# A change to a kernel

A Trainium2 kernel in Tile. Each change is traced through the code before it is run; then its result is given, and at the end why.

## The inputs

From the reference program:

~~~python
D_MODEL = 2048
BATCH = 1
SEQ = 256
DEPTH = 1
HEAD_DIM = 128
N_HEADS_A = 8
N_HEADS_B = 8
D_A = N_HEADS_A * HEAD_DIM
D_B = N_HEADS_B * HEAD_DIM
D_MIX = D_A + D_B
IDX_HEADS = 16
IDX_DIM = 64
DSA_TOPK_MAX = 256
MOBA_BLOCK = 256
MOBA_TOPK_MAX = 3
DSA_Q_CHUNK = 64
MOBA_Q_CHUNK = 16
RMS_EPS = 1e-6
NEG_INF = -1e30
COL_WIDTHS = [D_A, D_A, D_A, D_A,
              IDX_HEADS * IDX_DIM, IDX_DIM, IDX_HEADS,
              D_B, D_B, D_B, D_B]
D_IN = sum(COL_WIDTHS)
COL_SPLITS = [int(s) for s in np.cumsum(COL_WIDTHS)[:-1]]
CHUNK = 64
N_META = 16
D_ATTN = D_MODEL // 2
ATTN_HEADS = D_ATTN // HEAD_DIM
POOL_WINDOWS = (2, 4, 8, 16)
N_POOL_GROUPS = len(POOL_WINDOWS)
D_POOL = D_MODEL // 2
POOL_GROUP_DIM = D_POOL // N_POOL_GROUPS
D_FF = 11 * D_MODEL // 4
CONV_WIDTH = 3
Q_BLOCK = 128
EPS = 1e-6
SPLIT_SIZES = (D_ATTN, D_ATTN, D_ATTN, ATTN_HEADS, D_POOL, D_MODEL, D_MODEL)
SPLIT_IDX = tuple(int(i) for i in np.cumsum(SPLIT_SIZES)[:-1])
def setup_inputs(seed=0):
    out = dict(first_inputs(seed))
    for name, value in second_inputs(seed + 1).items():
        if name != "x":
            out[name + "_2"] = value
    return out
def setup_inputs(seed=0):
    import zlib
    import numpy as np
    out = dict(_drawn_inputs(seed))
    spreads = {}
    factors = {'b_ada': 5.698,
     'g_norm': 4.213,
     'q_norm_a': 8.0,
     'k_norm_a': 8.0,
     'k_norm_idx': 5.832,
     'q_norm_b': 8.0,
     'k_norm_b': 8.0,
     'mix_pre_g_2': 3.045,
     'mix_post_g_2': 13.31,
     'ffn_pre_g_2': 9.49,
     'ffn_conv_b_2': 10.053,
     'ffn_post_g_2': 20.787}
    for name, (base, spread) in spreads.items():
        noise = np.random.default_rng([zlib.crc32(name.encode()), seed]).standard_normal(out[name].shape)
        drawn = base * np.exp(spread * noise) if base else spread * noise
        out[name] = __import__('jax').numpy.asarray(drawn.astype(out[name].dtype))
    for name, factor in factors.items():
        out[name] = (out[name] * factor).astype(out[name].dtype)
    return out
~~~

## The kernel

This version passes the check below. Parts that the changes do not touch are left out, as marked.

~~~python
from contextlib import ExitStack
import numpy as np
import concourse.bass as bass
import concourse.bacc as bacc
import concourse.tile as tile
from concourse import mybir
from concourse._compat import with_exitstack
from concourse.bass_utils import run_bass_kernel_spmd
F32 = mybir.dt.float32
F32R = mybir.dt.float32r
BF16 = mybir.dt.bfloat16
AF = mybir.ActivationFunctionType
ALU = mybir.AluOpType
AX = mybir.AxisListType
PSUM = bass.MemoryType.PSUM
RAW, HI, LO, PAIRS = 8, 4, 4, 44
P = 128
D = 2048
KC = D // P
T = 256
NM = 16
TM = T + NM
Q0 = NM - 2
TQ = TM - Q0
H = 8
IH, ID = 16, 64
TOPK = 64
EPS = 1e-6
FF = 11 * D // 4
NFF = FF // P
NHALF = 2
FH = NFF // NHALF
KS = (3, 4, 4, 5)
KGROUPS = tuple((sum(KS[:j]), n) for j, n in enumerate(KS))
BIG = 1e33
NEG = -1e30
GONE = -3e38
SLOPES = [2.0 ** -(i + 1) for i in range(H)]
WINDOWS = (2, 4, 8, 16)
TMB = [("ka", 1024), ("qa", 0), ("va", 2048), ("kb", 6224), ("qb", 5200)]
C_ZA, C_QI, C_KI, C_VB, C_ZB = 3072, 4096, 5120, 7248, 8272
VEC = {}
def _vec_layout():
    at = 0
    for name, n in (("bada", 48), ("gnorm", 16), ("qna", 1), ("kna", 1), ("kni", 1), ("qnb", 1), ("knb", 1),
                    ("pre", 16), ("bq", 8), ("bk", 8), ("bv", 8), ("bf", 1), ("bu", 8), ("bga", 16), ("bgp", 16),
                    ("psc", 8), ("post", 16), ("fpre", 16), ("cw", 3 * 88), ("cb", 88)):
        VEC[name] = (at, n)
        at += n
    return at
NVEC = _vec_layout()
def pack(inp):
# ... lines 53 to 59 left out
    def fm(w):
        k, n = w.shape
        t = w.reshape(k // 1024, 8, P, n // P, P)
        return t.transpose(3, 0, 2, 1, 4).reshape(n // P, k // 1024, P, 1024)
    def tk(w):
        k, n = w.shape
        return w.reshape(k // P, P, n // 512, 512).transpose(2, 0, 1, 3)
# ... lines 67 to 88 left out
    vec = np.zeros((P, NVEC), f)
    def put(name, v):
        at, n = VEC[name]
        v = np.asarray(v)
        if v.shape[0] % P == 0:
            vec[:, at:at + n] = v.reshape(n, P).T
        else:
            vec[:v.shape[0], at] = v
    put("bada", a["b_ada"][0])
    put("gnorm", a["g_norm"][0])
    put("qna", a["q_norm_a"][0])
    put("kna", a["k_norm_a"][0])
    put("kni", np.concatenate([a["k_norm_idx"][0]] * 2))
    put("qnb", a["q_norm_b"][0])
# ... lines 103 to 115 left out
    put("cb", a["ffn_conv_b_2"][0])
    out["cT"] = a["c"][0].reshape(KC, P).T
    out["vec"] = vec
    return {k: np.ascontiguousarray(v) for k, v in out.items()}
@with_exitstack
def tile_hybrid_layers(ctx: ExitStack, tc: tile.TileContext, i: dict, out: bass.AP, dbg=None):
    nc = tc.nc
    dbg = dbg or (lambda *a: None)
    cp = ctx.enter_context(tc.tile_pool(name="const", bufs=1))
    wp = ctx.enter_context(tc.tile_pool(name="weights", bufs=1))
    up = ctx.enter_context(tc.tile_pool(name="pairs", bufs=PAIRS))
    sp = ctx.enter_context(tc.tile_pool(name="small", bufs=2))
    pm = ctx.enter_context(tc.tile_pool(name="pm", bufs=4, space=PSUM))
    pS = ctx.enter_context(tc.tile_pool(name="ps", bufs=2, space=PSUM))
    pT = ctx.enter_context(tc.tile_pool(name="pt", bufs=2, space=PSUM))
    keep = tc.keep_in_program_order
    def pair(name, shape=(P, 2, TM), dt=F32):
        return up.tile(list(shape), dt, name=name, tag="pair")
    def bank(name, f=2):
        return pair(name, (P, f, 512 // f))
    def tmp(name):
        return sp.tile([P, TM], F32, name=name, tag="tmp", bufs=4)
    def big(name):
        return sp.tile([P, 432], F32, name=name, tag="big", bufs=4)
    def ps_mm():
        return pm.tile([P, 512], F32, name="mm", tag="mm")
    def ps_s():
        return pS.tile([P, 512], F32, name="sc", tag="s")
    def ps_t():
        return pT.tile([P, 512], F32, name="tp", tag="t")
    def wraw(src, n=1024):
        r_ = wp.tile([P, 1024], F32, name="wr", tag="wr", bufs=RAW)
        d = r_[:, :n]
        if len(src.shape) == 3:
            d = d.rearrange("p (a b) -> p a b", a=src.shape[1])
        nc.sync.dma_start(d, src)
        return r_
    def wload(src, n=1024):
        r_ = wraw(src, n)
        h = wp.tile([P, 1024], F32R, name="wh", tag="wh", bufs=HI)
        lo = wp.tile([P, 1024], F32R, name="wl", tag="wl", bufs=LO)
        nc.scalar.copy(h[:, :n], r_[:, :n])
        nc.vector.tensor_tensor(lo[:, :n], r_[:, :n], h[:, :n].bitcast(F32), op=ALU.subtract)
        return h, lo
    def act_pair():
        t = pair("ap", dt=F32R)
        return t[:, 0, :], t[:, 1, :]
    def split(src, n):
        h, lo = act_pair()
        nc.scalar.copy(h[:, :n], src)
        nc.vector.tensor_tensor(lo[:, :n], src, h[:, :n].bitcast(F32), op=ALU.subtract)
        return h, lo
    def split_scaled(src, col, n):
        h, lo = act_pair()
        nc.scalar.activation(h[:, :n], src, AF.Copy, scale=col)
        nc.vector.scalar_tensor_tensor(lo[:, :n], src, col, h[:, :n].bitcast(F32), op0=ALU.mult, op1=ALU.subtract)
        return h, lo
    def mm3(ps, l, r_, start, stop):
        if len(l) == 1 or len(r_) == 1:
            nc.tensor.matmul(ps, l[-1], r_[-1], start=start, stop=stop)
            return
        nc.tensor.matmul(ps, l[0], r_[0], start=start, stop=False)
        nc.tensor.matmul(ps, l[0], r_[1], start=False, stop=False)
        nc.tensor.matmul(ps, l[1], r_[0], start=False, stop=stop)
    def cut(t, s):
        return tuple(x[:, s] for x in t)
    def fm_chunk(tiles, acts, n, first=0, m=P, off=0):
        ps = ps_mm()
        total = sum(t[1] for t in tiles)
        at = 0
        for src, nk in tiles:
            w = wload(src, nk * m)
            for j in range(nk):
                mm3(ps[:m, :n], cut(w, slice(j * m, (j + 1) * m)), cut(acts[first + at], slice(off, off + n)),
                    at == 0, at == total - 1)
                at += 1
        return ps
    def square(src, n):
        q = tmp("sq")[:, :n]
        nc.scalar.activation(q, src, AF.Square)
        return q
    def sumsq_add(ssum, src, n, first):
        if first:
            nc.scalar.activation(ssum[:, :n], src, AF.Square)
        else:
            nc.vector.tensor_tensor(ssum[:, :n], ssum[:, :n], square(src, n), op=ALU.add)
    def hold_clock(src, n):
        ps = ps_mm()
        for _ in range(n):
            nc.tensor.matmul(ps[:, :src.shape[-1]], ones, src, start=True, stop=True)
    def rsqrt_of(parts, count, n, ps=None, warm=0):
        ps = (ps_t() if ps is None else ps)[:, :n]
        for j, q in enumerate(parts):
            nc.tensor.matmul(ps, ones, q[:, :n], start=j == 0, stop=j == count - 1)
        y = sp.tile([P, TM], F32, name="rinv", tag="rinv", bufs=2)[:, :n]
        v_ = tmp("rv")[:, :n]
        t = tmp("rt")[:, :n]
        nc.scalar.activation(t, ps, AF.Ln, bias=eps, scale=1.0 / D)
        nc.scalar.activation(y, t, AF.Exp, scale=-0.5)
        nc.vector.tensor_scalar(v_, ps, 1.0 / D, EPS, op0=ALU.mult, op1=ALU.add)
        if warm:
            hold_clock(v_, warm)
        nc.vector.tensor_tensor(t, y, y, op=ALU.mult)
        nc.vector.scalar_tensor_tensor(t, t, -0.5, v_, op0=ALU.mult, op1=ALU.mult)
        nc.vector.scalar_tensor_tensor(y, t, 1.5, y, op0=ALU.add, op1=ALU.mult)
        return y
    def warm_ln():
        tc.keep_in_program_order(nc.scalar.preload_act_table_set("natural_log_exp_and_others"))
    def ssum_tile():
        return sp.tile([P, TM], F32, name="ss", tag="ss", bufs=2)
    r = cp.tile([P, KC, TM], F32, name="r")
    vec = cp.tile([P, NVEC], F32, name="vec")
    sc = cp.tile([P, 2, KC], F32, name="sc")
    nc.scalar.preload_act_table_set("exp_and_others")
    nc.sync.dma_start(sc[:, 0, :], i["cT"])
    nc.gpsimd.dma_start(vec, i["vec"])
    def v(name, j=0, n=1):
        at = VEC[name][0] + j
        return vec[:, at:at + n]
    ones = cp.tile([P, P], F32, name="ones")
    nc.vector.memset(ones, 1.0)
    eps = cp.tile([P, 1], F32, name="eps")
    nc.vector.memset(eps, EPS)
    ident = cp.tile([P, P], F32, name="ident")
    nc.gpsimd.memset(ident, 1.0)
    nc.gpsimd.affine_select(ident, ident, pattern=[[-1, P]], compare_op=ALU.is_equal, fill=0.0, base=0, channel_multiplier=1)
    ps = ps_t()
    for _ in range(8):
        nc.tensor.matmul(ps[:, :P], ones, ones, start=True, stop=True)
    nc.scalar.activation(sc[:, 1, :], sc[:, 0, :], AF.Tanh, scale=0.5)
    nc.vector.scalar_tensor_tensor(sc[:, 1, :], sc[:, 1, :], 1.0, sc[:, 0, :], op0=ALU.add, op1=ALU.mult)
    cB = cp.tile([P, 2, 1024], F32, name="cB")
    for j in range(4):
        ps = ps_mm()
        for q in range(4):
            k = 4 * j + q
            nc.tensor.matmul(ps[:, q * P:q * P + P], sc[:, 1, k:k + 1].to_broadcast([P, P]), ident, start=True, stop=True)
        nc.vector.tensor_scalar(cB[:, j // 2, (j % 2) * 512:(j % 2) * 512 + 512], ps, 0.5, None, op0=ALU.mult)
    neghalf = cp.tile([P, 16], F32, name="neghalf")
    nc.gpsimd.memset(neghalf, -0.5)
    HALF = (slice(0, 128), slice(128, 384))
    dist = pair("dist", (P, 384))
    for b, s in enumerate(HALF):
        n = s.stop - s.start
        nc.gpsimd.iota(dist[:, s], pattern=[[-1, n]], base=128 * b, channel_multiplier=1, allow_small_or_imprecise_dtypes=True)
        nc.gpsimd.affine_select(dist[:, s], dist[:, s], pattern=[[-1, n]], compare_op=ALU.is_ge, fill=BIG, base=128 * b, channel_multiplier=1)
    mod = cp.tile([P, 48], F32, name="mod")
    mpart = cp.tile([P, 48, 3], F32, name="mpart")
    qg = cp.tile([P, 2], F32, name="qg")
    nc.gpsimd.tensor_scalar(mpart[:, :, 2], v("bada", 0, 48), 0.0, None, op0=ALU.add)
    nc.gpsimd.tensor_scalar(mpart[:, 16:32, 2], mpart[:, 16:32, 2], 1.0, None, op0=ALU.add)
    nc.vector.tensor_scalar(qg[:, 0:1], v("qna"), P ** -0.5, None, op0=ALU.mult)
    nc.vector.tensor_scalar(qg[:, 1:2], v("qnb"), P ** -0.5, None, op0=ALU.mult)
    junk = [pair("junk", (P, 1024), BF16) for _ in range(2)]
    def ada(col):
        for hf in range(2):
            w = wraw(i["wada"][col, hf])
            nc.vector.tensor_tensor_reduce(junk[hf], w, cB[:, hf, :], 1.0, 0.0, op0=ALU.mult, op1=ALU.add,
                                           accum_out=mpart[:, col, hf:hf + 1])
    def mod_sum(c0, n):
        nc.vector.tensor_reduce(mod[:, c0:c0 + n], mpart[:, c0:c0 + n, :], axis=AX.X, op=ALU.add)
    hA = {}
    RINV = [None]
    def make_h(k):
        mod_sum(k, 1)
        mod_sum(16 + k, 1)
        x = tmp("xh")[:, :T]
        nc.vector.scalar_tensor_tensor(x, r[:, k, NM:], v("gnorm", k), RINV[0], op0=ALU.mult, op1=ALU.mult)
        h, lo = act_pair()
        nc.scalar.activation(h[:, :T], x, AF.Identity, scale=mod[:, 16 + k:17 + k], bias=mod[:, k:k + 1])
        nc.scalar.activation(x, x, AF.Identity, scale=mod[:, 16 + k:17 + k], bias=mod[:, k:k + 1])
        nc.vector.tensor_tensor(lo[:, :T], x, h[:, :T].bitcast(F32), op=ALU.subtract)
        hA[k] = (h, lo)
    NG = len(KGROUPS)
    acc = {}
    def acc_add(key, ps, g):
        if g == 0 or key in resident:
            acc[key] = bank("acc")
            nc.scalar.copy(acc[key].rearrange("p a b -> p (a b)"), ps)
        else:
            d = acc[key].rearrange("p a b -> p (a b)")
            nc.vector.tensor_tensor(d, ps, d, op=ALU.add)
    early = {}
    def k_tiles(src, k0, n):
        k = k0
        while k < k0 + n:
            m = min(2, k0 + n - k)
            yield [(k + j, j * 512) for j in range(m)], early.pop((id(src), k), None) or w_at(src, k, m)
            k += m
    def w_at(src, k, m):
        return wload(src[k:k + m].rearrange("a p f -> p a f"), m * 512)
    resident = {("ka", b, hf): None for b in range(2) for hf in range(2)}
    def tm_block(g, nm, b, src, k0, n):
        keys = [(nm, b, hf) for hf in range(2)]
        pss = []
        for hf, key in enumerate(keys):
            if key in resident:
                if g == 0:
                    resident[key] = ps_s() if hf == 0 else ps_t()
                pss.append(resident[key])
            else:
                pss.append(ps_mm())
        for ks, w in k_tiles(src, k0, n):
            for k, o in ks:
                for hf in range(2):
                    first = k == (0 if keys[hf] in resident else k0)
                    last = k == (KC if keys[hf] in resident else k0 + n) - 1
                    mm3(pss[hf], cut(hA[k], slice(hf * 128, hf * 128 + 128)), cut(w, slice(o, o + 512)), first, last)
        for hf, key in enumerate(keys):
            if key not in resident or g == NG - 1:
                acc_add(key, pss[hf], g)
    def fq_block(g, b, src, k0, n):
        ws = list(k_tiles(src, k0, n))
        for j in range(2):
            ps = ps_mm()
            for f in (2 * j, 2 * j + 1):
                for ks, w in ws:
                    for k, o in ks:
                        mm3(ps[:, (f % 2) * T:(f % 2) * T + T], cut(w, slice(o + f * P, o + f * P + P)), cut(hA[k], slice(0, T)),
                            k == k0, k == k0 + n - 1)
            acc_add(("qi", 2 * b + j), ps, g)
    def ki_block():
        ps = fm_chunk([(i["w1i"][0], 8), (i["w1i"][1], 8)], hA, T, m=ID + IH)
        t = tmp("ki")
        nc.scalar.copy(t[:ID + IH, :T], ps[:ID + IH, :T])
        tp = ps_mm()
        for hf in range(2):
            nc.tensor.transpose(tp[:, hf * 128:hf * 128 + ID + IH], t[:ID + IH, hf * 128:hf * 128 + 128], ident[:ID + IH, :ID + IH])
        return [tp[:, hf * 128:hf * 128 + ID + IH] for hf in range(2)]
    def merge(a, b):
        done = 0
        for n, f in enumerate(a):
            want = (n + 1) * len(b) // len(a)
            while done < want:
                b[done]()
                done += 1
            f()
    def group_steps(g):
        k0, n = KGROUPS[g]
        st = [lambda b=b: fq_block(g, b, w1q[b], k0, n) for b in range(2)]
        tm = [lambda b=b: tm_block(g, TMB[b // 2][0], b % 2, i["w1t"][b], k0, n) for b in range(10)]
        return st + tm
    def ada_steps(g):
        def last(k):
            ada(16 + k)
            make_h(k)
        k0, n = KGROUPS[g]
        return [f for k in range(k0, k0 + n) for f in (lambda k=k: ada(k), lambda k=k: last(k))]
    w1q = [i["w1q"][b] for b in range(2)]
    for j in range(4):
        nc.sync.dma_start(r[:, 4 * j:4 * j + 4, NM:], i["xT"][:, 4 * j:4 * j + 4, :])
    warm_ln()
    RINV[0] = rsqrt_of((square(r[:, k, NM:], T) for k in range(KC)), KC, T)
    st = ada_steps(0)
    for f in st[:-1]:
        f()
    early[id(w1q[0]), 0] = w_at(w1q[0], 0, 2)
    st[-1]()
    for g in range(NG - 1):
        merge(group_steps(g), ada_steps(g + 1))
        if g == 0:
            keep(nc.sync.dma_start(r[:, :, :NM], i["metaT"]))
    steps = group_steps(NG - 1)
    kiw = ki_block()
    kq = pair("kq", (P, 2, 2, ID))
    wix = sp.tile([P, 2, IH], F32, name="wix", bufs=1)
    kss = sp.tile([P, 2], F32, name="kss", bufs=1)
    krs = sp.tile([P, 2], F32, name="krs", bufs=1)
    for hf in range(2):
        sqt = tmp("sq")
        nc.scalar.activation(sqt[:, :ID], kiw[hf][:, :ID], AF.Square, accum_out=kss[:, hf:hf + 1])
        nc.scalar.activation(wix[:, hf, :], kiw[hf][:, ID:ID + IH], AF.Copy, scale=IH ** -0.5)
    nc.vector.tensor_scalar(kss, kss, 1.0 / ID, EPS, op0=ALU.mult, op1=ALU.add)
    nc.gpsimd.tensor_tensor(krs, kss, neghalf[:, :2], op=ALU.pow)
    for hf in range(2):
        for j in range(2):
            nc.vector.tensor_scalar(kq[:, hf, j, :], kiw[hf][:, :ID], krs[:, hf:hf + 1], None, op0=ALU.mult)
    kiT = pair("kiT", (P, T))
    def ki_transpose():
        tp = ps_t()
        for hf in range(2):
            nc.tensor.transpose(tp[:, hf * 128:hf * 128 + 128], kq[:, hf].rearrange("p a b -> p (a b)"), ident)
        nc.scalar.activation(kiT, tp[:, :T], AF.Copy, scale=v("kni"))
    score = pair("score", (P, 384))
    def index_head(hh):
        b = ID * (hh % 2)
        ch = hh // 2
        qt = acc["qi", ch // 2][b:b + ID, ch % 2, :]
        L = ps_s()
        nc.tensor.matmul(L[:, 0:128], qt[:, 0:128], kiT[b:b + ID, 0:128], start=True, stop=True)
        nc.tensor.matmul(L[:, 128:384], qt[:, 128:256], kiT[b:b + ID, :], start=True, stop=True)
        rl = big("rl")
        nc.scalar.activation(rl[:, :384], L[:, :384], AF.Relu, scale=ID ** -0.5)
        for hf, s in enumerate(HALF):
            w = wix[:, hf, hh:hh + 1]
            if hh == 0:
                nc.vector.tensor_scalar(score[:, s], rl[:, s], w, None, op0=ALU.mult)
            else:
                nc.vector.scalar_tensor_tensor(score[:, s], rl[:, s], w, score[:, s], op0=ALU.mult, op1=ALU.add)
    distm = pair("distm", (P, 384))
    m8 = sp.tile([P, 2, 8], F32, name="m8", bufs=1)
    def topk_start():
        for b, s in enumerate(HALF):
            nc.gpsimd.affine_select(score[:, s], score[:, s], pattern=[[-1, s.stop - s.start]], compare_op=ALU.is_ge, fill=NEG,
                                    base=128 * b, channel_multiplier=1)
    def topk_round():
        for hf, s in enumerate(HALF):
            nc.vector.max(m8[:, hf, :], score[:, s])
            nc.vector.match_replace(score[:, s], m8[:, hf, :], score[:, s], GONE)
    def topk_end():
        nc.vector.tensor_scalar(distm, score, -2e38, BIG, op0=ALU.is_gt, op1=ALU.mult)
        nc.vector.tensor_tensor(distm, distm, dist, op=ALU.add)
    heads = {}
    def head_norm(key, gain):
        nss = sp.tile([P, 16], F32, name="nss", bufs=2)
        nrs = sp.tile([P, 16], F32, name="nrs", bufs=2)
        for blk in range(2):
            for f in range(2):
                a = acc[key, blk, f].rearrange("p a b -> p (a b)")
                for h in range(4):
                    sqt = tmp("sq")
                    at = blk * 8 + f * 4 + h
                    nc.scalar.activation(sqt[:, :P], a[:, h * P:h * P + P], AF.Square, accum_out=nss[:, at:at + 1])
        nc.vector.tensor_scalar(nss, nss, 1.0 / P, EPS, op0=ALU.mult, op1=ALU.add)
        nc.gpsimd.tensor_tensor(nrs, nss, neghalf, op=ALU.pow)
        for blk in range(2):
            av = [acc[key, blk, f].rearrange("p a b -> p (a b)").rearrange("p (h d) -> p h d", h=4) for f in range(2)]
            for f in range(2):
                at = blk * 8 + f * 4
                nc.vector.tensor_tensor(av[f], av[f], nrs[:, at:at + 4, None].to_broadcast([P, 4, P]), op=ALU.mult)
            for pr in range(2):
                t = ps_t()
                for h in range(2):
                    for f in range(2):
                        nc.tensor.transpose(t[:, h * T + f * 128:h * T + f * 128 + 128], av[f][:, 2 * pr + h, :], ident)
                d = bank("hT")
                nc.scalar.activation(d.rearrange("p a b -> p (a b)"), t, AF.Copy, scale=gain)
                heads[key, 4 * blk + 2 * pr] = d[:, 0, :]
                heads[key, 4 * blk + 2 * pr + 1] = d[:, 1, :]
    gate_cols = list(range(32, 48))
    def next_gate():
        if gate_cols:
            ada(gate_cols.pop(0))
    for s_ in steps[:4]:
        s_()
    ki_transpose()
    blocks = steps[4:]
    ih = 0
    for b in range(8):
        blocks[b]()
        for _ in range(4):
            if ih < IH:
                index_head(ih)
                ih += 1
        if b < 5:
            next_gate()
        if b == 3:
            topk_start()
        if 4 <= b < 8:
            topk_round()
            topk_round()
        if b == 0:
            head_norm("ka", v("kna"))
        if b == 2:
            head_norm("qa", qg[:, 0:1])
        if b == 6:
            head_norm("kb", v("knb"))
    topk_end()
    head_norm("qb", qg[:, 1:2])
    zt = {}
    def silu2(z, src):
        n = src.shape[-1]
        t = bank("th").rearrange("p a b -> p (a b)")[:, :n]
        nc.scalar.activation(t, src, AF.Tanh, scale=0.5)
        nc.vector.scalar_tensor_tensor(z, t, 1.0, src, op0=ALU.add, op1=ALU.mult)
    def z_chunk(zi):
        ps = fm_chunk([(i["w1z"][zi, 0], 8), (i["w1z"][zi, 1], 8)], hA, T)
        if zi % 2 == 0:
            zt[zi // 2] = bank("z")
        silu2(zt[zi // 2][:, zi % 2, :], ps[:, :T])
    yA = {}
    def attn1(hh, qk, kk, vk, bias, at):
        q, k = heads[qk, hh], heads[kk, hh]
        va = [acc[vk, hh // 4, f].rearrange("p a b -> p (a b)")[:, (hh % 4) * P:(hh % 4) * P + P] for f in range(2)]
        S = ps_s()
        nc.tensor.matmul(S[:, 0:128], q[:, 0:128], k[:, 0:128], start=True, stop=True)
        nc.tensor.matmul(S[:, 128:384], q[:, 128:256], k, start=True, stop=True)
        bt = sp.tile([P, 384], F32, name="bt", tag="bt", bufs=2)
        nc.scalar.activation(bt, bias, AF.Copy, scale=-SLOPES[hh])
        ns, p = big("ns"), big("p")
        mx = sp.tile([P, 3], F32, name="mx", tag="mx", bufs=3)
        sm = sp.tile([P, 3], F32, name="sm", tag="sm", bufs=3)
        rs = sp.tile([P, 3], F32, name="rs", tag="rs", bufs=3)
        for hf, s in enumerate(HALF):
            nc.vector.tensor_tensor_reduce(ns[:, s], S[:, s], bt[:, s], -1.0, 3e38,
                                           op0=ALU.add, op1=ALU.min, accum_out=mx[:, hf:hf + 1])
        for hf, s in enumerate(HALF):
            nc.scalar.activation(p[:, s], ns[:, s], AF.Exp, scale=-1.0, bias=mx[:, hf:hf + 1], accum_out=sm[:, hf:hf + 1])
        nc.vector.reciprocal(rs[:, :2], sm[:, :2])
        for hf, s in enumerate(HALF):
            nc.vector.tensor_scalar(p[:, s], p[:, s], rs[:, hf:hf + 1], None, op0=ALU.mult)
        t = ps_t()
        for j in range(3):
            nc.tensor.transpose(t[:, j * 128:j * 128 + 128], p[:, j * 128:j * 128 + 128], ident)
        pt = big("pt")
        nc.scalar.copy(pt[:, :384], t[:, :384])
        y = ps_t()
        nc.tensor.matmul(y[:, 0:128], va[0], pt[:, 0:128], start=True, stop=True)
        nc.tensor.matmul(y[:, 128:256], va[0], pt[:, 128:256], start=True, stop=False)
        nc.tensor.matmul(y[:, 128:256], va[1], pt[:, 256:384], start=False, stop=True)
        z = zt[at // 2][:, at % 2, :]
        nc.vector.scalar_tensor_tensor(z, y[:, :T], 0.5, z, op0=ALU.mult, op1=ALU.mult)
        yA[at] = split(z, T)
    for zi in range(8):
        z_chunk(zi)
    for b in range(2):
        pss = [ps_mm() for _ in range(2)]
        for a, (ks, w) in enumerate(k_tiles(i["w1v"][b], 0, KC)):
            for k, o in ks:
                for hf in range(2):
                    mm3(pss[hf], cut(hA[k], slice(hf * 128, hf * 128 + 128)), cut(w, slice(o, o + 512)), k == 0, k == KC - 1)
            if a % 2 == 1:
                hh = b * 4 + a // 2
                attn1(hh, "qa", "ka", "va", distm, hh)
            next_gate()
        for hf in range(2):
            acc_add(("vb", b, hf), pss[hf], 0)
    for zi in range(8):
        z_chunk(8 + zi)
        next_gate()
        if zi:
            attn1(zi - 1, "qb", "kb", "vb", dist, 7 + zi)
    while gate_cols:
        next_gate()
    mod_sum(32, 16)
    rg = {}
    ss = ssum_tile()
    for part in range(2):
        for f in range(KC):
            ps = fm_chunk([(i["wout"][f, part], 8)], yA, T, first=8 * part)
            nc.vector.scalar_tensor_tensor(r[:, f, NM:], ps[:, :T], mod[:, 32 + f:33 + f], r[:, f, NM:],
                                           op0=ALU.mult, op1=ALU.add)
            if part == 0 and f == 0:
                attn1(7, "qb", "kb", "vb", dist, 15)
            if part == 1:
                rg[f] = split_scaled(r[:, f, :], v("pre", f), TM)
                if f < KC - 1:
                    sumsq_add(ss, r[:, f, :], TM, f == 0)
                if f == KC - 2:
                    warm_ln()
    dbg("r1", r)
    rinv = rsqrt_of((ss, square(r[:, KC - 1, :], TM)), 2, TM)
    mask = pair("mask", (P, 432))
    nc.gpsimd.memset(mask, 0.0)
    for s, n, base in ((0, 144, 16), (144, 272, 144), (416, 16, 14)):
        nc.gpsimd.affine_select(mask[:, s:s + n], mask[:, s:s + n], pattern=[[-1, n]], compare_op=ALU.is_ge, fill=NEG,
                                base=base, channel_multiplier=1)
    def proj(ch, n, off):
        ps = fm_chunk([(i["w2"][ch, 0], 8), (i["w2"][ch, 1], 8)], rg, n, off=off)
        t = tmp("pj")
        nc.vector.tensor_tensor(t[:, :n], ps[:, :n], rinv[:, off:off + n], op=ALU.mult)
        return t
    bqs = cp.tile([P, 8], F32, name="bqs")
    nc.vector.tensor_scalar(bqs, v("bq", 0, 8), P ** -0.5, None, op0=ALU.mult)
    fl = [pair("fl", (8, TM)) for j in range(3)]
    def forget():
# ... lines 582 to 584 left out
        nc.vector.scalar_tensor_tensor(fl[1], fl[0], -1.0, fl[0], op0=ALU.mult, op1=ALU.max)
        nc.scalar.activation(fl[2], fl[1], AF.Exp, scale=-1.0)
        nc.scalar.activation(fl[1], fl[2], AF.Ln, bias=1.0)
        nc.vector.scalar_tensor_tensor(fl[2], fl[0], 0.0, fl[1], op0=ALU.max, op1=ALU.add)
        cur, nxt, s = 2, 0, 1
        while s < TM:
            nc.vector.tensor_copy(fl[nxt][:, :s], fl[cur][:, :s])
            nc.vector.tensor_tensor(fl[nxt][:, s:], fl[cur][:, s:], fl[cur][:, :TM - s], op=ALU.add)
            cur, nxt = nxt, (1 if nxt == 0 else 0)
            s *= 2
        n2 = pair("n2", (8, 416))
        nc.vector.tensor_copy(n2[:, :144], fl[cur][:, :144])
        nc.vector.tensor_copy(n2[:, 144:], fl[cur])
        bd = pair("bd", (8, 8, 16))
        nc.vector.tensor_tensor(bd, ident[:8, :8, None].to_broadcast([8, 8, 16]), fl[cur][:, None, :16].to_broadcast([8, 8, 16]), op=ALU.mult)
        ps = ps_s()
        nc.tensor.matmul(ps[:2, :P], ones[:8, :2], bd.rearrange("p a b -> p (a b)"), start=True, stop=True)
        m2 = cp.tile([2, P], F32, name="mask2")
        nc.vector.tensor_tensor(m2.rearrange("p (a b) -> p a b", a=8), ps[:2, :P].rearrange("p (a b) -> p a b", a=8),
                                mask[:2, None, 416:432].to_broadcast([2, 8, 16]), op=ALU.add)
        n2h, n2l = (pair("n2p", (8, 416), F32R) for _ in range(2))
        nc.scalar.copy(n2h, n2)
# ... lines 607 to 609 left out
    def qkv(h):
        qk = pair("qk")
        q, k = qk[:, 0, :], qk[:, 1, :]
        t = proj(h, TQ, Q0)
        nc.scalar.activation(q[:, :TQ], t[:, :TQ], AF.Identity, scale=P ** -0.5, bias=bqs[:, h:h + 1])
        t = proj(8 + h, TM, 0)
        nc.scalar.activation(k, t, AF.Identity, bias=v("bk", h))
        t = proj(16 + h, TM, 0)
        vv = tmp("vv")
        nc.scalar.activation(vv, t, AF.Identity, bias=v("bv", h))
        tp = ps_t()
        nc.tensor.transpose(tp[:, 0:128], vv[:, 16:144], ident)
        nc.tensor.transpose(tp[:, 128:256], vv[:, 144:272], ident)
        nc.tensor.transpose(tp[:16, 256:384], vv[:, 0:16], ident)
        vt = pair("vt", (P, 384))
        nc.scalar.copy(vt[:, :256], tp[:, :256])
        nc.scalar.copy(vt[:16, 256:384], tp[:16, 256:384])
        return q, k, vt
    REGS = ((P, slice(2, 130), slice(0, 144), 144), (P, slice(130, 258), slice(144, 416), 272),
            (2, slice(0, 2), slice(416, 432), 16))
    def attn2(h, q, k, vt):
        S = ps_s()
        sel = one8[:, h:h + 1].to_broadcast([8, P])
        mx = sp.tile([P, 3], F32, name="mx", tag="mx", bufs=3)
        sm = sp.tile([P, 3], F32, name="sm", tag="sm", bufs=3)
        rs = sp.tile([P, 3], F32, name="rs", tag="rs", bufs=3)
# ... lines 636 to 640 left out
        nc.tensor.matmul(S[:2, 416:432], q[:, 0:2], k[:, :16], start=True, stop=True)
        for j, (m, qs, ks, n) in enumerate(REGS):
            b = mask[:m, ks] if j < 2 else mask2[:, 16 * h:16 * h + 16]
            nc.vector.tensor_tensor_reduce(ns[:m, ks], S[:m, ks], b, -1.0, 3e38,
                                           op0=ALU.add, op1=ALU.min, accum_out=mx[:m, j:j + 1])
        for j, (m, qs, ks, n) in enumerate(REGS):
            nc.scalar.activation(p[:m, ks], ns[:m, ks], AF.Exp, scale=-1.0, bias=mx[:m, j:j + 1], accum_out=sm[:m, j:j + 1])
        nc.vector.reciprocal(rs[:, :2], sm[:, :2])
        nc.vector.reciprocal(rs[:2, 2:3], sm[:2, 2:3])
        for j, (m, qs, ks, n) in enumerate(REGS):
            nc.vector.tensor_scalar(p[:m, ks], p[:m, ks], rs[:m, j:j + 1], None, op0=ALU.mult)
        t1 = ps_t()
        nc.tensor.transpose(t1[:, 0:128], p[:, 16:144], ident)
        nc.tensor.transpose(t1[:, 128:256], p[:, 160:288], ident)
        nc.tensor.transpose(t1[:, 256:384], p[:, 288:416], ident)
        t2 = ps_t()
        nc.tensor.transpose(t2[:16, 0:2], p[:2, 416:432], ident[:2, :2])
        nc.tensor.transpose(t2[:16, 2:130], p[:, 0:16], ident)
        nc.tensor.transpose(t2[:16, 130:258], p[:, 144:160], ident)
        q1 = big("q1")
        nc.scalar.copy(q1[:, :384], t1[:, :384])
        q2 = sp.tile([16, TQ], F32, name="q2", tag="q2", bufs=1)
# ... lines 663 to 668 left out
    one8 = cp.tile([8, 8], F32R, name="one8")
# ... lines 670 to 687 left out
        src, b, n = win[1], 0, 1
# ... lines 689 to 701 left out
    def pool_out(hf):
        w = wload(i["wpool"][hf])
        banks = [ps_s(), ps_s(), ps_t(), ps_t()]
        for g in range(2):
            for o in range(2):
                ps = banks[2 * g + o]
                for k in range(2):
                    c = (g * 2 + k) * 256 + o * P
                    mm3(ps[:, :TQ], cut(w, slice(c, c + P)), cut(dd[hf * 4 + g * 2 + k], slice(0, TQ)), k == 0, k == 1)
                j = hf * 4 + g * 2 + o
                po[j] = split_scaled(ps[:, :TQ], v("psc", j), TQ)
# ... lines 713 to 719 left out
    hb = cp.tile([P, 32], F32, name="hb")
    nc.vector.tensor_scalar(hb, v("bga", 0, 32), 0.5, None, op0=ALU.mult)
    def gate_tanh(f, j):
        t = proj(32 + 16 * j + f, TQ, Q0)
        if f % 2 == 0:
            gm[f // 2, j] = pair("gm")
        nc.scalar.activation(gm[f // 2, j][:, f % 2, :TQ], t[:, :TQ], AF.Tanh, scale=0.5, bias=hb[:, 16 * j + f:16 * j + f + 1])
    def gated(f, j, ps):
        g = gm[f // 2, j][:, f % 2, :TQ]
        nc.vector.scalar_tensor_tensor(g, g, 1.0, ps[:, :TQ], op0=ALU.add, op1=ALU.mult)
    def pooled(f):
        gated(f, 1, fm_chunk([(i["wpo"][f, 0], 8)], po, TQ))
# ... lines 732 to 753 left out
        ps = fm_chunk([(i["wo2"][f, 0], 8), (i["wo2"][f, 1], 8)], mx2, TQ)
# ... lines 755 to 763 left out
    rinv = rsqrt_of((ss, last), 2, TQ, warm=3)
    def post(k0, n):
        m, rr = mg[k0 // 2][:, k0 % 2:k0 % 2 + n, :TQ], r[:, k0:k0 + n, Q0:]
        keep(nc.vector.tensor_tensor(m, m, rinv[:, None, :].to_broadcast([P, n, TQ]), op=ALU.mult))
        keep(nc.vector.tensor_tensor(rr, m, rr, op=ALU.add))
    todo = []
    for k0, n in ((0, 1), (1, 1)) + tuple((k, 2) for k in range(2, KC, 2)):
# ... lines 771 to 779 left out
        x, col, (h, lo) = r[:, k, Q0:], v("fpre", k), rg[k]
        keep(nc.vector.scalar_tensor_tensor(lo[:, :TQ], x, col, h[:, :TQ].bitcast(F32), op0=ALU.mult, op1=ALU.subtract))
    def up_first():
        pss = [ps_s(), ps_s(), ps_t(), ps_t()]
        for a in range(8):
            w = wload(i["wup0"][a])
            for j in range(2):
                k = 2 * a + j
                for f in range(4):
                    o = j * 512 + f * P
                    mm3(pss[f][:, :TQ], cut(w, slice(o, o + P)), cut(rg[k], slice(0, TQ)), k == 0, k == KC - 1)
        return pss
    pss = up_first()
    ups = {}
    def up_chunk(j, e):
        ch = 2 * (j - 2) + e
        return fm_chunk([(i["wup"][ch, 0], 8), (i["wup"][ch, 1], 8)], rg, TQ)
# ... lines 797 to 800 left out
        last = square(r[:, KC - 1, Q0:], TQ)
# ... lines 802 to 806 left out
    def conv(ps, ch):
        a = tmp("ca")
        nc.vector.tensor_tensor(a[:, :TQ], ps[:, :TQ], rinv, op=ALU.mult)
        o = big("co")[:, :T]
        nc.scalar.activation(o, a[:, 2:TQ], AF.Identity, scale=v("cw", 2 * 88 + ch), bias=v("cb", ch))
        nc.vector.scalar_tensor_tensor(o, a[:, 1:TQ - 1], v("cw", 88 + ch), o, op0=ALU.mult, op1=ALU.add)
        nc.vector.scalar_tensor_tensor(o, a[:, 0:T], v("cw", ch), o, op0=ALU.mult, op1=ALU.add)
        return o
    def pair_out(j, og, ov):
        nc.scalar.activation(og, og, AF.Gelu_apprx_tanh)
        nc.vector.tensor_tensor(og, og, ov, op=ALU.mult)
        gg[j] = split(og, T)
# ... lines 819 to 822 left out
    gain = []
    fss = sp.tile([P, 2, 4], F32, name="fss", bufs=1)
    fms = sp.tile([P, 2], F32, name="fms", bufs=1)
    frs = sp.tile([P, 2], F32, name="frs", bufs=1)
    def order(n):
        if n == 1:
            return [(hf, 0, e) for e in range(2) for hf in range(2)]
        return [(hf, q, e) for hf in range(2) for q in range(n) for e in range(2)]
    def down_end(hf, fb, between=lambda: None):
        o = ffa[hf, fb]
        nc.vector.tensor_tensor(o, pss[hf], o, op=ALU.add)
        sq = flat(bank("sqo"))
        nc.scalar.activation(sq, o, AF.Square, accum_out=fss[:, hf, fb:fb + 1])
        between()
        nc.vector.tensor_tensor(o, o, gain[fb], op=ALU.mult)
    def residual_T(*fbs):
        for fb in fbs:
            for hf in range(2):
                t = ps_t()
                for q in range(4):
                    nc.tensor.transpose(t[:, q * P:q * P + P], r[:, 4 * fb + q, NM + hf * P:NM + hf * P + P], ident)
                rT[hf, fb] = flat(bank("rT"))
                nc.scalar.copy(rT[hf, fb], t)
    def flat(t):
        return t.rearrange("p a b -> p (a b)")
# ... lines 848 to 872 left out
    def finish(hf, fb):
        o = ffa[hf, fb]
        keep(nc.vector.scalar_tensor_tensor(o, o, frs[:, hf:hf + 1], rT[hf, fb], op0=ALU.mult, op1=ALU.add))
        (nc.sync, nc.scalar)[fb % 2].dma_start(out[hf * P:hf * P + P, fb * 512:fb * 512 + 512], o)
    def fnorm(hf):
        m = fms[:, hf:hf + 1]
        keep(nc.vector.tensor_reduce(m, fss[:, hf, :], axis=AX.X, op=ALU.add))
        keep(nc.vector.tensor_scalar(m, m, 1.0 / D, EPS, op0=ALU.mult, op1=ALU.add))
        nc.gpsimd.tensor_tensor(frs[:, hf:hf + 1], m, neghalf[:, :1], op=ALU.pow)
# ... lines 882 to 887 left out
def build(arrays, dbg=None):
    nc = bacc.Bacc("TRN2", target_bir_lowering=False, num_devices=1)
    ins = {k: nc.dram_tensor(f"in_{k}_dram", a.shape, F32, kind="ExternalInput").ap() for k, a in arrays.items()}
    out = nc.dram_tensor("out_0_dram", (T, D), F32, kind="ExternalOutput").ap()
    with tile.TileContext(nc, schedule_with_timeline_sim=True) as tc:
        tile_hybrid_layers(tc, ins, out, dbg=(lambda n, t: dbg(nc, n, t)) if dbg else None)
    return nc
def kernel(**inputs):
    arrays = pack(inputs)
    nc = build(arrays)
    res = run_bass_kernel_spmd(nc, [{f"in_{k}_dram": a for k, a in arrays.items()}], core_ids=[0])
    o = res.results[0]["out_0_dram"]
    return np.ascontiguousarray(np.asarray(o).reshape(1, T, D))
~~~

## The check

Each version is built for the chip and then run in the instruction-level simulator with its race detector on. The run must end, and the outputs must be finite and agree with the reference within bounds. A version can fail by a data race, a semaphore race, a deadlock, NaN or inf, wrong values, a read of memory that it has not written, or a refusal by the build. The simulator fills memory that was never written with NaN and refuses most reads of bytes that still belong to an earlier tile. Tile gives a tile its slot at its first write; tiles of one tag take their slots in the order in which the code first writes them, while other ready work may be reordered; a deadlock over slots is found when the kernel is built.

## Change 1, to the kernel above

~~~diff
--- before.py
+++ after.py
@@ -226,9 +226,15 @@
     r = cp.tile([P, KC, TM], F32, name="r")
     vec = cp.tile([P, NVEC], F32, name="vec")
     sc = cp.tile([P, 2, KC], F32, name="sc")
+    nc.scalar.dma_start(sc[:, 0, :], i["cT"])
     nc.scalar.preload_act_table_set("exp_and_others")
-    nc.sync.dma_start(sc[:, 0, :], i["cT"])
-    nc.gpsimd.dma_start(vec, i["vec"])
+    for j in range(4):
+        nc.sync.dma_start(r[:, 4 * j:4 * j + 4, NM:], i["xT"][:, 4 * j:4 * j + 4, :])
+    w00 = []
+    for c in (0, 16):
+        w00 += [wraw(i["wada"][c, hf]) for hf in range(2)]
+        if c == 0:
+            nc.sync.dma_start(vec, i["vec"])
     def v(name, j=0, n=1):
         at = VEC[name][0] + j
         return vec[:, at:at + n]
@@ -240,7 +246,7 @@
     nc.gpsimd.memset(ident, 1.0)
     nc.gpsimd.affine_select(ident, ident, pattern=[[-1, P]], compare_op=ALU.is_equal, fill=0.0, base=0, channel_multiplier=1)
     ps = ps_t()
-    for _ in range(8):
+    for _ in range(5):
         nc.tensor.matmul(ps[:, :P], ones, ones, start=True, stop=True)
     nc.scalar.activation(sc[:, 1, :], sc[:, 0, :], AF.Tanh, scale=0.5)
     nc.vector.scalar_tensor_tensor(sc[:, 1, :], sc[:, 1, :], 1.0, sc[:, 0, :], op0=ALU.add, op1=ALU.mult)
@@ -267,9 +273,9 @@
     nc.vector.tensor_scalar(qg[:, 0:1], v("qna"), P ** -0.5, None, op0=ALU.mult)
     nc.vector.tensor_scalar(qg[:, 1:2], v("qnb"), P ** -0.5, None, op0=ALU.mult)
     junk = [pair("junk", (P, 1024), BF16) for _ in range(2)]
-    def ada(col):
+    def ada(col, ws=None):
         for hf in range(2):
-            w = wraw(i["wada"][col, hf])
+            w = ws.pop(0) if ws else wraw(i["wada"][col, hf])
             nc.vector.tensor_tensor_reduce(junk[hf], w, cB[:, hf, :], 1.0, 0.0, op0=ALU.mult, op1=ALU.add,
                                            accum_out=mpart[:, col, hf:hf + 1])
     def mod_sum(c0, n):
@@ -277,10 +283,9 @@
     hA = {}
     RINV = [None]
     def make_h(k):
-        mod_sum(k, 1)
-        mod_sum(16 + k, 1)
         x = tmp("xh")[:, :T]
         nc.vector.scalar_tensor_tensor(x, r[:, k, NM:], v("gnorm", k), RINV[0], op0=ALU.mult, op1=ALU.mult)
+        nc.vector.tensor_reduce(mod[:, k:k + 17:16], mpart[:, k:k + 17:16, :], axis=AX.X, op=ALU.add)
         h, lo = act_pair()
         nc.scalar.activation(h[:, :T], x, AF.Identity, scale=mod[:, 16 + k:17 + k], bias=mod[:, k:k + 1])
         nc.scalar.activation(x, x, AF.Identity, scale=mod[:, 16 + k:17 + k], bias=mod[:, k:k + 1])
@@ -295,12 +300,11 @@
         else:
             d = acc[key].rearrange("p a b -> p (a b)")
             nc.vector.tensor_tensor(d, ps, d, op=ALU.add)
-    early = {}
     def k_tiles(src, k0, n):
         k = k0
         while k < k0 + n:
             m = min(2, k0 + n - k)
-            yield [(k + j, j * 512) for j in range(m)], early.pop((id(src), k), None) or w_at(src, k, m)
+            yield [(k + j, j * 512) for j in range(m)], w_at(src, k, m)
             k += m
     def w_at(src, k, m):
         return wload(src[k:k + m].rearrange("a p f -> p a f"), m * 512)
@@ -324,6 +328,42 @@
         for hf, key in enumerate(keys):
             if key not in resident or g == NG - 1:
                 acc_add(key, pss[hf], g)
+    def quad(g, k0, n):
+        pss = {}
+        tiles = {}
+        out = []
+        def begin():
+            for b in range(4):
+                for hf in range(2):
+                    key = (TMB[b // 2][0], b % 2, hf)
+                    if key in resident:
+                        if g == 0:
+                            resident[key] = ps_s() if hf == 0 else ps_t()
+                        pss[key] = resident[key]
+                    else:
+                        pss[key] = ps_mm()
+        def load(k):
+            m = min(2, k0 + n - k)
+            for b in range(4):
+                w = w_at(i["w1t"][b], k, m)
+                for j in range(m):
+                    tiles[b, k + j] = w, j * 512
+        def step(k):
+            if k == k0:
+                begin()
+            if (k - k0) % 2 == 0 and (0, k) not in tiles:
+                load(k)
+            for b in range(4):
+                w, o = tiles.pop((b, k))
+                for hf in range(2):
+                    key = (TMB[b // 2][0], b % 2, hf)
+                    mm3(pss[key], cut(hA[k], slice(hf * 128, hf * 128 + 128)), cut(w, slice(o, o + 512)),
+                        k == (0 if key in resident else k0), k == (KC if key in resident else k0 + n) - 1)
+            if k == k0 + n - 1:
+                for key, ps in pss.items():
+                    if key not in resident or g == NG - 1:
+                        acc_add(key, ps, g)
+        return [(1.38 * 4, k, lambda k=k: step(k)) for k in range(k0, k0 + n)], load
     def fq_block(g, b, src, k0, n):
         ws = list(k_tiles(src, k0, n))
         for j in range(2):
@@ -342,40 +382,86 @@
         for hf in range(2):
             nc.tensor.transpose(tp[:, hf * 128:hf * 128 + ID + IH], t[:ID + IH, hf * 128:hf * 128 + 128], ident[:ID + IH, :ID + IH])
         return [tp[:, hf * 128:hf * 128 + ID + IH] for hf in range(2)]
-    def merge(a, b):
-        done = 0
-        for n, f in enumerate(a):
-            want = (n + 1) * len(b) // len(a)
-            while done < want:
-                b[done]()
-                done += 1
-            f()
     def group_steps(g):
         k0, n = KGROUPS[g]
-        st = [lambda b=b: fq_block(g, b, w1q[b], k0, n) for b in range(2)]
-        tm = [lambda b=b: tm_block(g, TMB[b // 2][0], b % 2, i["w1t"][b], k0, n) for b in range(10)]
-        return st + tm
-    def ada_steps(g):
-        def last(k):
+        st, load = quad(g, k0, n)
+        st += [(1.38 * n, k0 + n - 1, lambda b=b: fq_block(g, b, w1q[b], k0, n)) for b in range(2)]
+        st += [(1.38 * n, k0 + n - 1, lambda b=b: tm_block(g, TMB[b // 2][0], b % 2, i["w1t"][b], k0, n)) for b in range(4, 10)]
+        return st, load
+    def ada_steps(k):
+        def last():
             ada(16 + k)
             make_h(k)
-        k0, n = KGROUPS[g]
-        return [f for k in range(k0, k0 + n) for f in (lambda k=k: ada(k), lambda k=k: last(k))]
+        return [lambda: ada(k), last]
+    def run(steps, ahead, at):
+        for cost, k, f in steps:
+            while ahead and (ahead[0][0] < at + cost or ahead[0][1] <= k):
+                ahead.pop(0)[2]()
+            f()
+            at += cost
+        return at
     w1q = [i["w1q"][b] for b in range(2)]
-    for j in range(4):
-        nc.sync.dma_start(r[:, 4 * j:4 * j + 4, NM:], i["xT"][:, 4 * j:4 * j + 4, :])
     warm_ln()
-    RINV[0] = rsqrt_of((square(r[:, k, NM:], T) for k in range(KC)), KC, T)
-    st = ada_steps(0)
-    for f in st[:-1]:
-        f()
-    early[id(w1q[0]), 0] = w_at(w1q[0], 0, 2)
-    st[-1]()
+    sqs = []
+    for j in range(8):
+        q = bank("sq")
+        nc.scalar.activation(q, r[:, 2 * j:2 * j + 2, NM:], AF.Square)
+        if j >= 4 and j % 2 == 1:
+            nc.vector.tensor_tensor(sqs[-1], sqs[-1], q, op=ALU.add)
+        else:
+            sqs.append(q)
+    nsum = [q[:, j, :] for q in sqs for j in range(2)]
+    RINV[0] = rsqrt_of(nsum, len(nsum), T)
+    for c in (0, 16):
+        ada(c, w00)
+    make_h(0)
+    groups = [group_steps(g) for g in range(NG)]
+    groups[0][1](0)
+    ahead = []
+    t = 0
     for g in range(NG - 1):
-        merge(group_steps(g), ada_steps(g + 1))
+        k0, n = KGROUPS[g + 1]
+        length = 16.6 * KGROUPS[g][1]
+        a = (5.5 * KGROUPS[g][1] if g == 0 else 5.5 * (KGROUPS[g][1] - 1))
+        z = length + 5.5 * (n - 1) - 9
+        ahead += [(t + a + (z - a) * (j + e / 2) / (n - 0.5), k0 + j, f) for j in range(n) for e, f in enumerate(ada_steps(k0 + j))]
+        t += length
+    ahead = [(0, k, f) for k in range(1, KS[0]) for f in ada_steps(k)] + ahead
+    at = 0
+    for g in range(NG - 1):
+        at = run(groups[g][0], ahead, at)
         if g == 0:
             keep(nc.sync.dma_start(r[:, :, :NM], i["metaT"]))
-    steps = group_steps(NG - 1)
+    heads = {}
+    def head_norm(key, gain):
+        nss = sp.tile([P, 16], F32, name="nss", bufs=2)
+        nrs = sp.tile([P, 16], F32, name="nrs", bufs=2)
+        for blk in range(2):
+            for f in range(2):
+                a = acc[key, blk, f].rearrange("p a b -> p (a b)")
+                for h in range(4):
+                    sqt = tmp("sq")
+                    at = blk * 8 + f * 4 + h
+                    nc.scalar.activation(sqt[:, :P], a[:, h * P:h * P + P], AF.Square, accum_out=nss[:, at:at + 1])
+        nc.vector.tensor_scalar(nss, nss, 1.0 / P, EPS, op0=ALU.mult, op1=ALU.add)
+        nc.gpsimd.tensor_tensor(nrs, nss, neghalf, op=ALU.pow)
+        for blk in range(2):
+            av = [acc[key, blk, f].rearrange("p a b -> p (a b)").rearrange("p (h d) -> p h d", h=4) for f in range(2)]
+            for f in range(2):
+                at = blk * 8 + f * 4
+                nc.vector.tensor_tensor(av[f], av[f], nrs[:, at:at + 4, None].to_broadcast([P, 4, P]), op=ALU.mult)
+            for pr in range(2):
+                t = ps_t()
+                for h in range(2):
+                    for f in range(2):
+                        nc.tensor.transpose(t[:, h * T + f * 128:h * T + f * 128 + 128], av[f][:, 2 * pr + h, :], ident)
+                d = bank("hT")
+                nc.scalar.activation(d.rearrange("p a b -> p (a b)"), t, AF.Copy, scale=gain)
+                heads[key, 4 * blk + 2 * pr] = d[:, 0, :]
+                heads[key, 4 * blk + 2 * pr + 1] = d[:, 1, :]
+    at = run(groups[NG - 1][0][:KS[-1]], ahead, at)
+    steps = [f for _, _, f in groups[NG - 1][0][KS[-1]:]]
+    head_norm("ka", v("kna"))
     kiw = ki_block()
     kq = pair("kq", (P, 2, 2, ID))
     wix = sp.tile([P, 2, IH], F32, name="wix", bufs=1)
@@ -425,43 +511,16 @@
     def topk_end():
         nc.vector.tensor_scalar(distm, score, -2e38, BIG, op0=ALU.is_gt, op1=ALU.mult)
         nc.vector.tensor_tensor(distm, distm, dist, op=ALU.add)
-    heads = {}
-    def head_norm(key, gain):
-        nss = sp.tile([P, 16], F32, name="nss", bufs=2)
-        nrs = sp.tile([P, 16], F32, name="nrs", bufs=2)
-        for blk in range(2):
-            for f in range(2):
-                a = acc[key, blk, f].rearrange("p a b -> p (a b)")
-                for h in range(4):
-                    sqt = tmp("sq")
-                    at = blk * 8 + f * 4 + h
-                    nc.scalar.activation(sqt[:, :P], a[:, h * P:h * P + P], AF.Square, accum_out=nss[:, at:at + 1])
-        nc.vector.tensor_scalar(nss, nss, 1.0 / P, EPS, op0=ALU.mult, op1=ALU.add)
-        nc.gpsimd.tensor_tensor(nrs, nss, neghalf, op=ALU.pow)
-        for blk in range(2):
-            av = [acc[key, blk, f].rearrange("p a b -> p (a b)").rearrange("p (h d) -> p h d", h=4) for f in range(2)]
-            for f in range(2):
-                at = blk * 8 + f * 4
-                nc.vector.tensor_tensor(av[f], av[f], nrs[:, at:at + 4, None].to_broadcast([P, 4, P]), op=ALU.mult)
-            for pr in range(2):
-                t = ps_t()
-                for h in range(2):
-                    for f in range(2):
-                        nc.tensor.transpose(t[:, h * T + f * 128:h * T + f * 128 + 128], av[f][:, 2 * pr + h, :], ident)
-                d = bank("hT")
-                nc.scalar.activation(d.rearrange("p a b -> p (a b)"), t, AF.Copy, scale=gain)
-                heads[key, 4 * blk + 2 * pr] = d[:, 0, :]
-                heads[key, 4 * blk + 2 * pr + 1] = d[:, 1, :]
     gate_cols = list(range(32, 48))
     def next_gate():
         if gate_cols:
             ada(gate_cols.pop(0))
-    for s_ in steps[:4]:
+    for s_ in steps[:2]:
         s_()
     ki_transpose()
-    blocks = steps[4:]
+    blocks = steps[2:]
     ih = 0
-    for b in range(8):
+    for b in range(6):
         blocks[b]()
         for _ in range(4):
             if ih < IH:
@@ -471,16 +530,13 @@
             next_gate()
         if b == 3:
             topk_start()
-        if 4 <= b < 8:
+        if b >= 4:
             topk_round()
             topk_round()
-        if b == 0:
-            head_norm("ka", v("kna"))
-        if b == 2:
+        if b == 1:
             head_norm("qa", qg[:, 0:1])
-        if b == 6:
+        if b == 4:
             head_norm("kb", v("knb"))
-    topk_end()
     head_norm("qb", qg[:, 1:2])
     zt = {}
     def silu2(z, src):
@@ -528,6 +584,9 @@
         yA[at] = split(z, T)
     for zi in range(8):
         z_chunk(zi)
+        if zi < TOPK // 8 - 4:
+            topk_round()
+    topk_end()
     for b in range(2):
         pss = [ps_mm() for _ in range(2)]
         for a, (ks, w) in enumerate(k_tiles(i["w1v"][b], 0, KC)):
~~~

### Trace

1. Hunks, in order.
 - Loads: `sc` comes by the scalar queue; four `r` loads move up; four `wada` tiles (`w00`, tag "wr", 8 slots) load early; `vec` moves to sync.
 - Warm-up: 8 matmuls become 5, in one "t" bank.
 - `ada` takes optional tiles.
 - `make_h`: two `mod_sum` calls become one strided reduce on `mod`, `mpart`.
 - `early` is removed.
 - `quad` is new: eight PSUM banks, tags "wr", "wh", "wl".
 - `merge` becomes `run` with `ahead`; the sum of squares uses eight "pair" banks.
 - `head_norm` moves up; "ka" runs before `ki_block`.
 - The tail loop has 6 blocks; four `topk_round` calls and `topk_end` move to the z loop.

2. Loads. `wraw` is defined above the new use. `w00` takes 4 of 8 "wr" slots. `ada(0, w00)` pops two and `ada(16, w00)` pops the other two, hf 0 then 1, matching `cB[:, hf, :]`. The bias part `mpart[:, :, 2]` reads `vec`, whose DMA is traced earlier. Do the `r` loads collide with the later `metaT` load? They write columns `NM:`, it writes `:NM`; disjoint. The Trainium skill's page on DMA says an ACT-issued plain copy is HWDGE, so `nc.scalar.dma_start` is legal, and the Tanh reading `sc` carries the dependency.

3. Warm-up and squares. The warm-up bank is never read, so 5 matmuls change no value. Squares: j=0..3 append; j=4 appends; j=5 adds into it; j=6 appends; j=7 adds. Six banks give 12 parts, and `len(nsum)` is 12, so the stop flag falls on the last matmul. All 16 chunks are counted once. `q` is [P, 2, 256], as is `r[:, 2*j:2*j+2, NM:]`.

4. `make_h`. `k:k + 17:16` names k and k+16; for k=15 that is 15 and 31, inside 48. Input is [P, 2, 3], reduced on X to [P, 2], which fits the output. Both `ada(k)` and `ada(16+k)` precede it, also for k=0. The free-axis step is an ordinary element step on VectorE, and the partition stays dim 0. Whether the slicing syntax takes a step is not shown by another printed line; nothing printed refuses it.

5. `quad`, PSUM. b=0,1 are "ka", resident: two `ps_s` and two `ps_t`, all of both pools. b=2,3 are "qa": four `ps_mm`, all of that pool. Does anything else ask for a bank between `step(k0)` and the last step? `run` interleaves only `ada` and `make_h`, which use none. At the last step of a group "qa" is evacuated and the four "mm" banks return for `fq_block`. "ka" keeps its banks through group 3, as `tm_block` did. The earlier "t" banks (warm-up, rsqrt) have all their accesses traced before. Each key has its own bank, so one group's start flag does not clear another's bits: the Trainium skill's PSUM page makes that clear bank-wide, and here no bank is shared. Start is k==0 for "ka" and k==k0 for "qa"; stops are k==15 and k0+n-1.

6. `quad`, weights. `load(0)` makes four pairs, filling all 4 "wh" and 4 "wl", with two k each. Step 0 uses k=0, step 1 uses k=1, then step 2 loads m=1. Group 1 loads at 3 and 5; group 3 at 11, 13, 15 (m=1). No other `wload` comes between a load and its last step; `ada` uses only "wr". `fq_block` lists at most 3 tiles for n=5. So no hi/lo slot is requested while four are held by later-needed work. Raw tiles wait on the earlier copy and subtract of `wload` and on the reduces of `ada`; those of `wload` wait in turn on earlier matmuls, whose `hA` comes from earlier `make_h` calls. No cycle.

7. `run`. For group 0 the prepended entries (k=1,2, time 0) pop before step 0, since 0 < 5.52. For group 1, everything up to k=3 is popped at the latest at step k=3, by the `<= k` clause; the list is empty at the latest at the final step, k=15. `ahead` rises in k, so `hA[k]` always exists. `groups[NG - 1][0][:KS[-1]]` is exactly the five quad steps; the remaining 8 are two fq and six tm blocks.

8. "pair" slots, 44. After group 3's quad: 16 `hA`, `dist`, 2 `junk`, 20 acc banks (qi, qa, va, kb, qb) are 39; "ka" adds 4, giving 43. `head_norm("ka")`: first hT makes 44; the second pair of transposes releases two ka banks before the second hT; likewise for blk 1; it ends at 43. `kq` makes 44. `kiT` is written after the `kq` transposes, which free `kq`: 44. Then `score` wants a 45th. Is that a deadlock? The four "big" slots let relu of heads 0 to 3 finish without `score`; those are all readers of `acc["qi", 0]`, which frees one. The old code met the same point with ka acc banks in place of hT. Head 0's score write then proceeds, freeing the rl tiles in turn.

9. Tail loop. `blocks` are va, va, kb, kb, qb, qb. Index heads end at b=3; `topk_start` follows; rounds run 2 at b=4 and 2 at b=5. "qa" is complete after the quad, so `head_norm("qa")` at b=1 is sound; heads 4 to 7 have released `qi` 1 by then. "kb" is complete after b=3 and used at b=4; "qb" after b=5 and used after the loop. Rounds in the z loop: `TOPK // 8 - 4` is 4, giving 8 rounds, 64 entries. `topk_end` precedes the first `attn1`, the first reader of `distm`.

10. Slots in the z loop. Live: 19 plus 16 hT plus 4 va is 39, and `score` is 40 (previously `distm` held that place). z0 to z2 make 43; `th` at zi=6 makes 44; z3 asks for a 45th while `th` waits on z3's write. Can something free a slot? The S matmuls of `attn1` 0 and 1 need only q and k, both in the first hT bank of "qa" and "ka", and the two `ps_s` banks. They need neither `distm` nor a pair slot, so as ready work they run and release two banks. z3 gets a slot. Then `distm` is first written with 42 live (37, score, four z), making 43, after which `score` goes. The two held S banks drain once `distm` exists; `topk_end` needs no PSUM. The old code was equally tight here, with the same exit, so the shift of `distm` behind z adds no cycle.

11. Names. `heads` and `head_norm` are defined before use; `at` and `t` at outer level are shadowed by locals inside `head_norm`. `mod_sum` remains for columns 32 to 47. `early` and `merge` have no remaining uses. `w1q` is set before `group_steps` is called. Gate columns: 5, then 16 calls and the drain, cover all 16.

12. Weighing. No value, bank or order fault was found. The riskiest access is the pair-slot request of z3 beside the still-live `score`; it closes on the S matmuls `nc.tensor.matmul(S[:, 0:128], q[:, 0:128], k[:, 0:128], ...)`, which free two hT banks. Residual doubt lies in that tight pool and in the stepped slice. The forecast is a pass.

Verdict before the run: it passes the check (chance of passing: 84 in 100).

### Result

The version passed the check.

## Why change 1 passed

A near version read memory that it had not written, or went out of bounds:

~~~text
RuntimeError: Attempt to read data for sbuf tensor vec_77 (id: 7) accessed memory that's uninitialized
~~~

From that version to this one:

~~~diff
--- before.py
+++ after.py
@@ -231,4 +231,9 @@
     for j in range(4):
         nc.sync.dma_start(r[:, 4 * j:4 * j + 4, NM:], i["xT"][:, 4 * j:4 * j + 4, :])
+    w00 = []
+    for c in (0, 16):
+        w00 += [wraw(i["wada"][c, hf]) for hf in range(2)]
+        if c == 0:
+            nc.sync.dma_start(vec, i["vec"])
     def v(name, j=0, n=1):
         at = VEC[name][0] + j
@@ -406,6 +411,4 @@
         else:
             sqs.append(q)
-    w00 = [wraw(i["wada"][c, hf]) for c in (0, 16) for hf in range(2)]
-    nc.sync.dma_start(vec, i["vec"])
     nsum = [q[:, j, :] for q in sqs for j in range(2)]
     RINV[0] = rsqrt_of(nsum, len(nsum), T)
~~~

The place most easily broken is the first use of `vec`. The change drops `nc.gpsimd.dma_start(vec, i["vec"])` and must put another write ahead of every traced read. It does: `nc.sync.dma_start(vec, i["vec"])` sits in the `w00` loop at c == 0, directly before `def v`. The first reads follow later: `nc.gpsimd.tensor_scalar(mpart[:, :, 2], v("bada", 0, 48), ...)` and the two `qg` lines with `v("qna")` and `v("qnb")`. Tile therefore records a read after a write, and those readers wait for the DMA although it is on another queue.

The near version issued the same DMA only after the squares loop, below those reads. Tile derives dependencies from the traced access history, so a write traced later can at most be ordered behind the read; it cannot supply it. The message, `sbuf tensor vec_77 ... uninitialized`, fits that. It names the tensor but not the reader; the `mpart` line or a `qg` line is likely. Hunk 1 adds the early write and hunk 2 removes the late one.

The deciding rule, that the write must be traced before the read, comes from Tile's dependency tracking and the code order; the message confirms it. In the kernel before the change, the early `gpsimd` DMA gave the protection.

On a chip. No chip run of this version is shown, and a pass in the simulator leaves that open.

The trace in hindsight. The forecast was right. Step 2 decided it: the bias part "reads `vec`, whose DMA is traced earlier". It named only `mpart`; the `qg` reads close by the same order. Step 12 ranked the slot request of z3 as riskiest, and the near version failed at `vec` instead. The slot counts of steps 8 and 10 recount to 39, 43, 44 and 40, 43, 44, 42. Step 10's exit rests on reordering of ready work, which the check's own text allows. The pass settles for the build and simulator the tight "pair" pool and the stepped slice `k:k + 17:16` that step 4 left open.

To carry over. When a change moves the DMA that fills a constant tile in Tile, find every traced read of that tile, including reads through a helper such as `v(...)`, and check that the DMA stands above the first one in code order.
